# A change to a kernel

A Trainium2 kernel in raw Bass. Each change is traced through the code before it is run; then its result is given, and at the end why.

## The inputs

From the reference program:

~~~python
D_MODEL = 1024
BATCH = 1
SEQ = 256
DEPTH = 2
CHUNK = 64
N_A_LAYERS = DEPTH // 2
N_B_LAYERS = DEPTH - N_A_LAYERS
A_HEADS = 8
A_KEY_DIM = 128
A_VAL_DIM = D_MODEL // A_HEADS
A_FORGET_DIM = A_HEADS * A_KEY_DIM
A_IN_DIM = 2 * A_FORGET_DIM + 2 * D_MODEL
B_HEADS = 16
B_HEAD_DIM = D_MODEL // B_HEADS
B_DIM = B_HEADS * B_HEAD_DIM
B_PAST_CHUNKS = 8
B_BAND = (B_PAST_CHUNKS + 1) * CHUNK
REL_CLIP = 256
N_REL = REL_CLIP + CHUNK
FFN_DIM = -(-8 * D_MODEL // (3 * 256)) * 256
NORM_EPS = 1e-6
N_MOD = 6
MASK_VALUE = -1e30
MIN_FORGET = 1e-30
DEPTH_2 = 1
MEM_LEN = 256
EPS = 1e-6
HEAD_DIM = 64
ATTN_WIDTH = D_MODEL // 2
ATTN_Q_HEADS = ATTN_WIDTH // HEAD_DIM
ATTN_KV_HEADS = 2
ATTN_REP = ATTN_Q_HEADS // ATTN_KV_HEADS
KV_WIDTH = ATTN_KV_HEADS * HEAD_DIM
WINDOW = 128
ATTN_BLOCK = 128
SGU_WIDTH = D_MODEL - ATTN_WIDTH
SGU_GROUP_DIM = 64
SGU_GROUPS = SGU_WIDTH // SGU_GROUP_DIM
SGU_CHUNK = 128
IN_WIDTH = ATTN_WIDTH + 2 * KV_WIDTH + 2 * SGU_WIDTH
X_HEADS = 4
def setup_inputs(seed=0):
    out = dict(first_inputs(seed))
    for name, value in second_inputs(seed + 1).items():
        if name != "x":
            out[name + "_2"] = value
    return out
def setup_inputs(seed=0):
    import zlib
    import numpy as np
    out = dict(_drawn_inputs(seed))
    spreads = {}
    factors = {'norm_mix': 2.833,
     'a_out_norm': 3.177,
     'kv_norm': 8.0,
     'q_norm_2': 2.971,
     'attn_sinks_2': 3.686,
     'sgu_norm_2': 5.084,
     'norm_cross_2': 8.0,
     'norm_mem_2': 6.437,
     'cq_norm_2': 8.0,
     'ck_norm_2': 8.0,
     'norm_ffn_2': 8.0}
    for name, (base, spread) in spreads.items():
        noise = np.random.default_rng([zlib.crc32(name.encode()), seed]).standard_normal(out[name].shape)
        drawn = base * np.exp(spread * noise) if base else spread * noise
        out[name] = __import__('jax').numpy.asarray(drawn.astype(out[name].dtype))
    for name, factor in factors.items():
        out[name] = (out[name] * factor).astype(out[name].dtype)
    return out
~~~

## The kernel

This version passes the check below. Parts that the changes do not touch are left out, as marked.

~~~python
from contextlib import ExitStack
import concourse.bass as bass
from concourse import mybir
P = 128
ALU = mybir.AluOpType
ACT = mybir.ActivationFunctionType
F32 = mybir.dt.float32
F32R = mybir.dt.float32r
I32 = mybir.dt.int32
U8 = mybir.dt.uint8
AX = mybir.AxisListType.X
D = 1024
DC = D // P
T = 256
# ... lines 15 to 32 left out
NBUF = 4
LOOKAHEAD = NBUF - 1
# ... lines 35 to 39 left out
def table2():
    at = 0
    for name, rows in (("norm_mix", 16), ("norm_ffn", 16), ("a_lb", 8), ("kv_norm", 8), ("final_norm", 8),
                       ("norm_mix_2", 8), ("norm_cross_2", 8), ("norm_mem_2", 8), ("norm_ffn_2", 8),
# ... lines 44 to 50 left out
def plan():
    slots, pieces, jobs = [], [], {}
# ... lines 53 to 58 left out
        jobs[name] = [slot("gemv", matrix, 256 * i) for i in range(n)]
# ... lines 60 to 68 left out
    def extra(job, engine, n):
        jobs[job] = [bank_of({}, engine, True) for _ in range(n)]
    def piece(s, half, job, engine=None):
# ... lines 72 to 76 left out
        jobs.setdefault(job, []).append(p)
        return p
    def linear(job, matrix, first, n, engine):
        for i in range(n):
            s = slot("lin", matrix, first + 256 * i)
            for half in range(2):
                piece(s, half, job, engine)
# ... lines 84 to 117 left out
    for i in range(1, 8):
        job, first = (("zf", D), ("q", -D))[i // 4]
        linear(job, "a_in", first + 256 * i, 1, "act")
# ... lines 121 to 135 left out
    for i in range(12):
        job, matrix, first = (("kv_k", "kv", 0), ("kv_v", "kv", 0), ("b_q", "b_q", -2 * D))[i // 4]
        linear(job, matrix, first + 256 * i, 1, "act")
# ... lines 139 to 151 left out
    linear("out2", "out2", 0, 4, "dve")
    linear("cq", "cq", 0, 4, "act")
    linear("co", "co", 0, 4, "dve")
    return slots, pieces, jobs
def two_blocks(nc, x, c, mod_w, mod_b, norm_mix, norm_ffn, ffn_w_in, ffn_w_out, a_w_in, a_w_out, a_lb,
               a_out_norm, kv_norm, kv_mod_w, kv_mod_b, kv_w, b_w_q, b_w_o, b_rel_bias, final_norm, mem_2,
               norm_mix_2, w_in_2, q_norm_2, k_norm_2, attn_sinks_2, sgu_norm_2, sgu_w_2, sgu_b_2,
               out_norm_attn_2, out_norm_sgu_2, w_out_2, norm_cross_2, norm_mem_2, w_cq_2, w_ck_2, w_cv_2,
               cq_norm_2, ck_norm_2, w_co_2, norm_ffn_2, w_router_group_2, w_router_expert_2, w1_2, w3_2,
               w2_2, out):
    slots, pieces, jobs = plan()
    matrices = {"mod0": mod_w[0], "mod1": mod_w[1], "modkv": kv_mod_w, "a_in": a_w_in[0], "a_out": a_w_out[0],
                "ffn_in0": ffn_w_in[0], "ffn_in1": ffn_w_in[1], "ffn_out0": ffn_w_out[0],
                "ffn_out1": ffn_w_out[1], "kv": kv_w, "b_q": b_w_q[0], "b_o": b_w_o[0], "in2": w_in_2,
                "out2": w_out_2, "ck": w_ck_2, "cv": w_cv_2, "cq": w_cq_2, "co": w_co_2}
# ... lines 167 to 170 left out
    with ExitStack() as ctx:
# ... lines 172 to 176 left out
        arena = sb("arena", [P, ARENA])
# ... lines 178 to 217 left out
        def vec(name, i=0):
            return vec2[:, VEC[name] + i:VEC[name] + i + 1]
# ... lines 220 to 255 left out
        mem_tok, memT = part(15872, TB, D), part(17920, DC, T)
# ... lines 257 to 269 left out
        piece_done = sem("piece_done")
# ... lines 271 to 295 left out
        u_hi, u_lo = sem("u_hi"), sem("u_lo")
# ... lines 297 to 323 left out
        def wait_out(eng, p):
            eng.wait_ge(lin_out[p["engine"]], p["turn"])
# ... lines 326 to 332 left out
        ADDED = {"a_out": 1, "b_o": 2, "out2": 3, "co": 4}
# ... lines 334 to 358 left out
        LAST = {job: ps_[-1]["w"] for job, ps_ in jobs.items() if "w" in ps_[-1]}
        GATE, (HALF1,), (HALF0,) = jobs["w_gate"], jobs["w_half1"], jobs["w_half0"]
        xor_i = part(12288, 3, P)
        def pairs(job):
            return [jobs[job][n:n + 2] for n in range(0, len(jobs[job]), 2)]
# ... lines 364 to 369 left out
        HEADS = [("B", n) for n in range(HB)] + [("W", n) for n in range(HW)] + [("X", n) for n in range(HX)]
        FIRST = {"B": 0, "W": HB, "X": HB + HW}
        COUNT = {"B": HB, "W": HW, "X": HX}
# ... lines 373 to 381 left out
        def before_b(a):
            return (2 * min(a, HB) + 5 * min(max(a - FIRST["W"], 0), HW) + 3 * max(a - FIRST["X"], 0))
        def runs(kind):
            if kind == "X":
                return slice(0, 256), slice(256, 512), slice(0, 512)
            if kind == "W":
                return slice(0, 129), slice(129, 386), slice(1, 385)
            return slice(0, 128), slice(128, 384), slice(0, 384)
        def blocks(kind):
            if kind == "X":
                return [(0, 0), (128, 2), (256, 1), (384, 3)]
            off = 1 if kind == "W" else 0
            return [(off, 0), (off + 128, 1), (off + 256, 2)]
        def drains(kind, i):
            if kind == "X":
                return 12 + i
            return {"B": 0, "W": 8}[kind] + i // 2 if i % 2 == 1 else None
        def o_bank(kind, i):
            k = 12 + i if kind == "X" else {"B": 0, "W": 8}[kind] + i // 2
# ... lines 401 to 403 left out
        FILL = jobs["ck"] + jobs["cv"]
# ... lines 405 to 416 left out
        w_sq = sem("w_sq")
# ... lines 418 to 424 left out
        x_tp, x_tc = sem("x_tp"), sem("x_tc")
# ... lines 426 to 496 left out
        CROSS_DONE = jobs["co"][-1]["turn"]
# ... lines 498 to 506 left out
        def _(sp):
# ... lines 508 to 514 left out
            for s in slots:
                n = s["n"]
                if n == jobs["co"][0]["slot"]:
# ... lines 518 to 532 left out
            sp.wait_ge(lo_done, LAST["cq"] + 1)
            load_w1(1, 1)
            sp.wait_ge(lo_done, jobs["co"][3]["w"] + 1)
            load_w3(1, 1)
            sp.wait_ge(lo_done, LAST["co"] + 1)
            load_w2(1, 1)
            sp.wait_ge(piece_done, LAST["co"] + 1)
# ... lines 540 to 650 left out
        def _(act):
            split = [0]
            def hi_upto(w):
                while split[0] <= min(w, len(pieces) - 1):
                    p = pieces[split[0]]
                    act.wait_ge(slot_in[p["slot"] % RING], slot_use(p["slot"]))
                    if p["w"] >= NBUF:
                        act.wait_ge(piece_done, p["w"] - NBUF + 1)
                    act.activation(piece_buf(p, 0), piece_src(p), ACT.Copy).then_inc(hi_done, 1)
                    split[0] += 1
            def result(pair):
                for p in pair:
                    hi_upto(p["w"] + LOOKAHEAD)
                act.wait_ge(piece_done, pair[1]["w"] + 1)
            def gemv_rows(group):
                act.wait_ge(gemv_mm, 8 * group + 8)
                act.activation(gsb[:, group, :], gps(group), ACT.Copy).then_inc(gemv_sb, 1)
            def root(name):
                act.wait_ge(sum_done, STATS[name] + 1)
                act.activation(stat[:, 2:4], stps[:, 0:2], ACT.Sqrt, scale=1.0 / D, bias=EPS).then_inc(std_done, 1)
            def squares(name, src, written, job=None, third=None):
                for n, chunks in enumerate(CHUNKS):
                    if job and n < 4:
                        hi_upto(jobs[job][2 * n + 1]["w"] + LOOKAHEAD)
                    if third and n == 2:
                        hi_upto(third)
# ... lines 677 to 683 left out
            def added(job):
                return lambda n: ((h_first, ADDED[job]) if n == 3 else
                                  (lin_out["dve"], jobs[job][2 * min(n, 3)]["turn"]))
            def table_of(func, at=48):
                act.activation(stat[:, at:at + 1], ones[:, 0:1], func)
            def operand_hi(name, shift, after, order=range(DC)):
                if after is not None:
                    act.wait_ge(piece_done, after + 1)
                for n, c_ in enumerate(order):
                    act.wait_ge(scaled, 8 * SCALED[name] + n + 1)
                    bias = shift(c_) if shift else 0.0
                    act.activation(u[:, 0, c_, :], sq[:, c_, :], ACT.Identity, bias=bias).then_inc(u_hi, 1)
# ... lines 696 to 702 left out
            for name, src in (("norm_mix", norm_mix.rearrange("l (r p) -> (l r) p", p=P)),
# ... lines 704 to 709 left out
                              ("norm_mem_2", norm_mem_2.rearrange("(r p) -> r p", p=P)),
# ... lines 711 to 728 left out
            act.activation(gsb[:].rearrange("p a n -> p (a n)"), ps[:, 6, :], ACT.Copy).then_inc(rows_sb, 1)
            hi_upto(1)
# ... lines 731 to 737 left out
            for r in range(8):
# ... lines 739 to 741 left out
                if r < 4:
                    act.activation(vA[:, :, 256 * n:256 * (n + 1)], bank(pair), ACT.Copy).then_inc(lin_out["act"], 1)
                else:
                    act.activation(gA[:, 2 * n:2 * n + 2, :], bank(pair), ACT.Silu).then_inc(lin_out["act"], 1)
                if r == 3:
                    act.wait_ge(rows_mm, 1)
                    act.activation(gsb[:].rearrange("p a n -> p (a n)"), ps[:, 6, :], ACT.Copy).then_inc(rows_sb, 1)
# ... lines 749 to 751 left out
            for b in range(2):
                act.wait_ge(a_mm, 4 * 8 + b + 1)
                act.activation(attA[:, 4 * b:4 * b + 4, 1, :],
                               ps[:, b, :].rearrange("p (h t) -> p h t", h=4), ACT.Copy).then_inc(a_x, 1)
# ... lines 756 to 761 left out
            for hh in range(HA):
                act.wait_ge(a_g, hh + 1)
                act.activation(u[:, 0, hh, :], sq[:, hh, :], ACT.Copy).then_inc(a_hi, 1)
            hi_upto(jobs["a_out"][0]["w"] + LOOKAHEAD)
            def ffn_act(layer, name, shift, before):
                squares(name, h, added(before), before)
                root(name)
                operand_hi(name, shift, LAST[before])
                for i in range(FFI):
# ... lines 771 to 776 left out
                    for p in jobs[f"up{layer}_{i}"]:
                        hi_upto(p["w"] + LOOKAHEAD)
                    if i > 0:
                        for p in jobs[f"down{layer}_{i - 1}"]:
                            hi_upto(p["w"] + LOOKAHEAD - 1)
                    wait_out(act, jobs[f"up{layer}_{i}"][1])
                    if fi >= 2:
                        act.wait_ge(piece_done, jobs[f"down{(fi - 2) // FFI}_{(fi - 2) % FFI}"][1]["w"] + 1)
                    act.activation(hid[:, fi % 2, 0, :, :], hidden[:, i % 2, :, :], ACT.Copy).then_inc(f_hi, 1)
                    if (layer, i) in ((0, 4), (0, 8), (1, 9)):
                        act.wait_ge(rows_mm, 5 if layer == 1 else 1 + i // 4)
                        act.activation(gsb[:].rearrange("p a n -> p (a n)"), ps[:, 7, :], ACT.Copy)\
                           .then_inc(rows_sb, 1)
                hi_upto(LAST[f"down{layer}_{FFI - 1}"] + LOOKAHEAD - 1)
            ffn_act(0, "ffn0", lambda c_: mod[:, 24 + c_:25 + c_], "a_out")
            def attention_act(kind, hi_out, between=lambda i: None):
                first, n = FIRST[kind], COUNT[kind]
                r0, r1, every = runs(kind)
                def exps(i):
                    a = first + i
                    act.wait_ge(at_b, before_b(a + 1))
                    if i >= 2:
                        act.wait_ge(at_t, a - 1)
                    for m, r in enumerate((r0, r1)):
                        src = sc_sb[:, i % 2, r] if kind == "W" else ps[:, 2 + i % 2, r]
                        act.activation(pr_sb[:, i % 2, r], src, ACT.Exp,
                                       scale=q_rstd[:, 2 * i + m:2 * i + m + 1] if kind == "X" else 1.0,
                                       bias=small[:, 0, 2 * a + m:2 * a + m + 1],
                                       accum_out=small[:, 1, 2 * a + m:2 * a + m + 1]).then_inc(at_e, 1)
                def copy(i):
                    a = first + i
                    act.wait_ge(at_t, a + 1)
                    if i >= 2:
                        act.wait_ge(at_o, a - 1)
                    w = 128 * len(blocks(kind))
                    act.activation(pt_sb[:, i % 2, 0:w], ps[:, 4 + i % 2, 0:w], ACT.Copy).then_inc(at_pt, 1)
                def drain(i):
                    if drains(kind, i) is not None:
                        act.wait_ge(at_o, first + i + 1)
                        k, bank_ = o_bank(kind, i)
                        hi_out(i, bank_).then_inc(at_hi, 1)
                table_of(ACT.Exp)
                if kind == "X":
                    for i in range(n + 2):
                        if i < n:
                            exps(i)
                        if 1 <= i <= n:
                            copy(i - 1)
                        if i >= 2:
# ... lines 826 to 831 stand in the diff
                            exps(i)
                        if i >= 2:
                            copy(i - 2)
                    if j >= 2:
                        drain(2 * j - 3)
                    between(2 * j)
                    if j == n // 2:
                        drain(n - 1)
                    between(2 * j + 1)
            def kv_act():
                squares("kv", h, lambda n: (acc_done, CHUNKS[n].stop), third=jobs["kv_k"][2]["w"])
                root("kv")
                operand_hi("kv", lambda c_: mod[:, 48 + c_:49 + c_], LAST["up0_10"])
                for n, pair in enumerate(pairs("kv_k")):
                    result(pair)
                    act.activation(kB[:, 2 * n:2 * n + 2, :], bank(pair), ACT.Copy).then_inc(lin_out["act"], 1)
                    if n == 0:
# ... lines 849 to 853 left out
                        act.activation(stat[:, 52:54], stat[:, 50:52], ACT.Sqrt, scale=1.0 / D, bias=EPS)\
                           .then_inc(mem_std, 1)
                for n, pair in enumerate(pairs("kv_v")):
                    result(pair)
                    act.activation(vB[:, :, 256 * n:256 * (n + 1)], bank(pair), ACT.Copy).then_inc(lin_out["act"], 1)
            kv_act()
            operand_hi("mix1", lambda c_: mod[:, 64 + c_:65 + c_], LAST["kv_v"])
            def queries(pair):
                n = pairs("b_q").index(pair)
                result(pair)
                act.activation(qB[:, 2 * n:2 * n + 2, :], bank(pair), ACT.Copy, scale=0.125).then_inc(lin_out["act"], 1)
            queries(pairs("b_q")[0])
            act.wait_ge(rows_mm, 4)
            act.activation(late_rows, ps[:, 4:6, :], ACT.Copy).then_inc(rows_sb, 1)
            queries(pairs("b_q")[1])
            def amid_b(i):
                if i == 0:
                    hi_upto(jobs["b_q"][7]["w"])
                elif i in (1, 4):
                    queries(pairs("b_q")[2 if i == 1 else 3])
                elif i in (2, 3):
                    hi_upto(jobs["b_o"][2 * i - 3]["w"])
            def out_hi(i, o):
                if i == 1:
                    act.wait_ge(piece_done, LAST["b_q"] + 1)
                return act.activation(u[:, 0, i // 2, :], o[:, 0:T], ACT.Copy)
            drained = [0]
            def memory(i):
                hi_upto(min(FILL[0]["w"] + filled(min(i - 1, HW)) + 3, LAST["cv"] + 2))
                while 2 * drained[0] + 2 <= min(filled(min(i - 1, HW)), 14):
                    n, pair = drained[0], FILL[2 * drained[0]:2 * drained[0] + 2]
                    act.wait_ge(piece_done, pair[1]["w"] + 1)
                    if n < 4:
                        act.activation(key_sq[:, 2 * n:2 * n + 2, :], bank(pair), ACT.Square).then_inc(x_sq, 1)
                        act.activation(kX[:, 2 * n:2 * n + 2, :], bank(pair), ACT.Copy).then_inc(lin_out["act"], 1)
                    else:
                        m = n - 4
                        act.activation(vX[:, :, 256 * m:256 * (m + 1)], bank(pair), ACT.Copy)\
                            .then_inc(lin_out["act"], 1)
                    drained[0] += 1
            attention_act("B", out_hi, amid_b)
            hi_upto(jobs["b_o"][0]["w"] + LOOKAHEAD)
            ffn_act(1, "ffn1", lambda c_: mod[:, 88 + c_:89 + c_], "b_o")
            squares("mix_2", h, lambda n: (acc_done, 8 + CHUNKS[n].stop), third=jobs["in2"][2]["w"])
            root("mix_2")
            act.wait_ge(fin, 3)
            act.activation(stat[:, 14:16], stat[:, 12:14], ACT.Sqrt, scale=1.0 / D, bias=EPS).then_inc(fin, 1)
            operand_hi("mix_2", None, LAST["up1_10"])
            def in2_act():
                for n, pair in enumerate(pairs("in2")):
# ... lines 904 to 909 stand in the diff
                    if n == 3:
                        act.wait_ge(w_ss, 1)
                        act.activation(stat[:, 16:32], stps[:, 0:16], ACT.Sqrt, bias=64 * EPS).then_inc(w_std, 1)
                        act.activation(k_std, acc[:, 0, :], ACT.Sqrt, scale=1.0 / 64, bias=EPS).then_inc(w_std, 1)
                    if n < 2:
                        act.activation(sq[:, 2 * n:2 * n + 2, :], bank(pair), ACT.Square).then_inc(w_sq, 1)
                        act.activation(qW[:, 2 * n:2 * n + 2, :], bank(pair), ACT.Copy,
                                       scale=vec("q_norm_2")).then_inc(lin_out["act"], 1)
                    elif n == 2:
                        act.activation(sq[:, 4, :], bank(pair)[:, 0, :], ACT.Square).then_inc(w_sq, 1)
                        act.activation(k_raw, bank(pair)[:, 0, :], ACT.Copy)
                        act.activation(vW, bank(pair)[:, 1, :].rearrange("p (b n) -> p b n", b=TB),
                                       ACT.Copy).then_inc(lin_out["act"], 1)
                    elif n < 5:
                        act.activation(uW[:, 2 * n - 6:2 * n - 4, :], bank(pair), ACT.Gelu_apprx_tanh)\
                            .then_inc(lin_out["act"], 1)
# ... lines 926 to 938 stand in the diff
                    act.wait_ge(w_sq, 5)
                    act.activation(gst[:, 2:4], gst[:, 0:2], ACT.Sqrt, scale=1.0 / 512, bias=EPS).then_inc(w_std, 1)
                    table_of(ACT.Exp)
                elif i == 4:
                    wait_out(act, GATE[1])
                    act.wait_ge(u_lo, 8 * OPERANDS["mem"] + 8)
                    act.activation(sq[:, 4:8, :], mix[:, 4:8, :], ACT.Square).then_inc(w_sq, 1)
                elif i == 7:
                    act.wait_ge(at_hi, 10)
                    act.activation(sq[:, 0:2, :], mix[:, 0:2, :], ACT.Square).then_inc(w_sq, 1)
                elif i == 8:
                    table_of(ACT.Sqrt)
                elif i == 9:
# ... lines 952 to 954 left out
                    act.activation(half_std[:, 0, :], lin[HALF0["out"] % 2][:, 0, :], ACT.Sqrt, scale=1.0 / 512,
                                   bias=EPS).then_inc(lin_out["act"], 1)
                memory(i)
                if i == 6:
                    act.wait_ge(w_ss, 2)
                    act.activation(half_std[:, 1, :], lin[HALF1["out"] % 2][:, 0, :], ACT.Sqrt, scale=1.0 / 512,
                                   bias=EPS).then_inc(lin_out["act"], 1)
            attention_act("W", lambda i, o: act.activation(mix[:, i // 2, :], o[:, 0:T], ACT.Copy), between_w)
            assert drained[0] == 7
            operand_hi("mixed", None, LAST["cv"], MIXED)
            act.activation(vX[:, :, 768:D], bank(FILL[14:16]), ACT.Copy).then_inc(lin_out["act"], 1)
            act.wait_ge(x_ss, 1)
            act.activation(x_rstd, acc[:, 0:4, :], ACT.Sqrt, scale=1.0 / 256, bias=EPS).then_inc(x_std, 1)
            squares("cross", h, added("out2"), "out2")
            root("cross")
            operand_hi("cross", None, LAST["out2"])
            def head_queries(n):
# ... lines 972 to 976 left out
                for m in range(2):
                    ins = act.activation(qX[:, 2 * n + m, :], bank(pair)[:, m, :], ACT.Copy,
                                         scale=vec("cq_norm_2", m))
# ... lines 980 to 984 left out
            def between_x(i):
                if i == 0:
                    head_queries(3)
                elif i == 1:
# ... lines 989 to 991 left out
                    hi_upto(jobs["co"][3]["w"])
# ... lines 993 to 998 left out
            attention_act("X", lambda i, o: act.activation(
                u[:, 0, 2 * i:2 * i + 2, :], o.rearrange("p (c t) -> p c t", c=2), ACT.Copy), between_x)
            squares("moe", h, added("co"), "co")
# ... lines 1002 to 1006 left out
            for b in range(TB):
                act.wait_ge(m_tok, b + 1)
                act.activation(
                    hn_tok[:, b, :].rearrange("p (k c q) -> p k c q", k=DC, c=DC),
                    ps[:, 2 + 2 * b:4 + 2 * b, :].rearrange("p j (c k q) -> p k (j c) q", c=DC // 2, k=DC), ACT.Copy)\
# ... lines 1012 to 1014 left out
            def expert_act(n, k):
# ... lines 1016 to 1018 left out
                act.activation(tt, ps[:, 1, 0:256], ACT.Copy).then_inc(m_tc, 1)
                act.wait_ge(m_y, n + 1)
                for j in range(2):
                    act.activation(y_sb[64 * k:64 * k + 64, 512 * j:512 * (j + 1)], ps[64 * j:64 * j + 64, 6, :],
                                   ACT.Copy).then_inc(m_yc, 1)
            def results_hi(n, pair):
                act.wait_ge(m_gr, pair + 1)
                act.wait_ge(m_yc, 2 * n + 2)
                act.activation(y_split[:, 0, :], y_sb, ACT.Copy, scale=slot_gate).then_inc(m_yh, 1)
# ... lines 1028 to 1035 left out
            act.activation(tt, ps[:, 1, 0:256], ACT.Copy).then_inc(m_tc, 1)
            for half, (done, count) in enumerate(((y_half, 1), (m_y, NE))):
                act.wait_ge(done, count)
                act.activation(y_sb[64:128, 512 * half:512 * half + 256], ps[0:64, 6 + half, 0:256], ACT.Copy)\
# ... lines 1040 to 1048 left out
            for j, done in enumerate((half_all, m_all)):
                act.wait_ge(done, 1)
                act.activation(hn_tok[:, 0, 512 * j:512 * (j + 1)], ps[:, 2 + j, :], ACT.Copy).then_inc(out_act, 1)
# ... lines 1052 to 1055 left out
        def _(dve):
            split = [0]
            def lo_upto(w):
                while split[0] <= min(w, len(pieces) - 1):
                    p = pieces[split[0]]
                    dve.wait_ge(hi_done, p["w"] + 1)
                    dve.tensor_tensor(piece_buf(p, 1), piece_src(p), piece_buf(p, 0).bitcast(F32),
                                      ALU.subtract).then_inc(lo_done, 1)
                    split[0] += 1
            def result(pair):
                for p in pair:
                    lo_upto(p["w"] + LOOKAHEAD)
                dve.wait_ge(piece_done, pair[1]["w"] + 1)
# ... lines 1069 to 1089 left out
            def operand(name, src, gains, shift, order=range(DC)):
# ... lines 1091 to 1093 left out
                for n in range(DC + 1):
# ... lines 1095 to 1098 left out
                    if name == "mix0" and n == 1:
                        lo_upto(1)
# ... lines 1101 to 1103 left out
                    dve.wait_ge(u_hi, 8 * i + n)
# ... lines 1105 to 1121 left out
                                                       op0=ALU.mult, op1=ALU.add)
                    ins.then_inc(rows_done if j == s["depth"] - 1 else rows_half, 1)
            def add_gated(job, gate):
                for n, pair in enumerate(pairs(job)):
                    result(pair)
                    for m in range(2):
                        c_ = 2 * n + m
                        ins = dve.scalar_tensor_tensor(out=h[:, c_, :], in0=bank(pair)[:, m, :],
                                                       scalar=gate(c_) if gate else 1.0, in1=h[:, c_, :],
                                                       op0=ALU.mult, op1=ALU.add)
# ... lines 1132 to 1137 stand in the diff
            si, ti, xi = (xor_i[:, n, :] for n in range(3))
            dve.tensor_tensor(xi.bitcast(I32), si.bitcast(I32), ti.bitcast(I32), ALU.bitwise_xor).then_inc(mask_made, 1)
            dve.tensor_tensor(si, ti.bitcast(I32), si.bitcast(I32), ALU.is_lt).then_inc(mask_made, 1)
            dve.wait_ge(mask_made, 2)
            dve.tensor_copy(ti, xi.bitcast(I32)).then_inc(mask_made, 1)
            dve.wait_ge(mask_made, 3)
            dve.scalar_tensor_tensor(out=xi, in0=si, scalar=1000.0, in1=ti, op0=ALU.mult, op1=ALU.add).then_inc(mask_made, 1)
            dve.wait_ge(mask_made, 4)
            dve.tensor_scalar(masks[:, 0, :], xi, 0.0, None, ALU.is_equal).then_inc(mask_made, 1)
            for n, H in enumerate(LEVELS):
# ... lines 1148 to 1182 left out
            for n, p in enumerate(jobs["zf"]):
                lo_upto(p["w"] + LOOKAHEAD)
# ... lines 1185 to 1193 left out
            for n, p in enumerate(jobs["q"]):
                lo_upto(p["w"] + LOOKAHEAD)
# ... lines 1196 to 1228 left out
            for r in range(8):
                if r < 7:
                    for p in jobs[("v" if r < 4 else "g") + str(r)]:
                        lo_upto(p["w"] + LOOKAHEAD)
                select(r)
                if r < 7:
                    lo_upto(jobs[("v" if r + 1 < 4 else "g") + str(r + 1)][0]["w"] + LOOKAHEAD)
# ... lines 1236 to 1238 left out
            for p in jobs["g7"]:
                lo_upto(p["w"] + LOOKAHEAD)
            wait_out(dve, jobs["g7"][-1])
            for n in range(4):
                two = slice(2 * n, 2 * n + 2)
                dve.wait_ge(a_sq, n + 1)
                dve.scalar_tensor_tensor(out=qA[:, two, :], in0=acc[:, two, :], scalar=vec("a_out_norm"),
# ... lines 1246 to 1266 left out
            def ffn_dve(layer, name, gains, shift, gate, between=lambda i: None):
                lo_upto(jobs[f"gate{layer}_0"][0]["w"] + LOOKAHEAD - 1)
                norm_rstd(name)
                operand(name, h, gains, shift)
                for i in range(FFI):
                    fi = layer * FFI + i
                    for p in jobs[f"gate{layer}_{i}"]:
                        lo_upto(p["w"] + LOOKAHEAD)
# ... lines 1275 to 1281 left out
                    if i > 0:
                        for p in jobs[f"down{layer}_{i - 1}"]:
                            lo_upto(p["w"] + LOOKAHEAD - 1)
                    between(i)
# ... lines 1286 to 1294 left out
                lo_upto(LAST[f"down{layer}_{FFI - 1}"] + LOOKAHEAD - 1)
                for c_ in range(DC):
                    if c_ % 4 < 2:
                        dve.wait_ge(acc_bank, 2 * layer + c_ // 4 + 1)
                    else:
                        dve.wait_ge(piece_done, jobs[f"down{layer}_{FFI - 1}"][c_ // 4]["w"] + 1)
# ... lines 1301 to 1317 left out
                dve.wait_ge(gemv_col, 6)
                dve.tensor_tensor(mod[:, 80:104], modps[:, 80:104], vec1[:, 80:104], ALU.add).then_inc(mod_done, 1)
                dve.wait_ge(mod_done, 11)
                dve.scalar_tensor_tensor(out=gain[:, 4, :], in0=mod[:, 96:96 + DC], scalar=1.0,
                                         in1=vec2[:, VEC["norm_ffn"] + DC:VEC["norm_ffn"] + 2 * DC],
                                         op0=ALU.add, op1=ALU.mult).then_inc(mod_done, 1)
            def last_gate():
                dve.wait_ge(gemv_col, 7)
                dve.tensor_tensor(mod[:, 104:112], modps[:, 104:112], vec1[:, 104:112], ALU.add).then_inc(mod_done, 1)
                dve.wait_ge(mod_done, 13)
# ... lines 1328 to 1334 stand in the diff
                    a, at = first + i, before_b(first + i)
                    if i >= 2:
                        dve.wait_ge(at_e, 2 * (a - 1))
                    src, maxima = ps[:, 2 + i % 2, :], small[:, 0, 2 * a:2 * a + 2]
                    if kind == "W":
                        dve.tensor_copy(sc_sb[:, i % 2, 0:386:385],
                                        sinks[:, i:i + 1].to_broadcast([P, 2])).then_inc(at_b, 1)
                    dve.wait_ge(at_s, a + 1)
                    if kind == "X" and i == 2:
                        dve.wait_ge(x_std, 3)
                        dve.reciprocal(q_rstd[:, 4:8], stat[:, 20:24]).then_inc(x_rs, 1)
                        dve.wait_ge(x_rs, 6)
                    if kind == "W":
                        for m, (c0, c1) in enumerate(((0, P), (P, 3 * P))):
                            dve.scalar_tensor_tensor(out=sc_sb[:, i % 2, 1 + c0:1 + c1], in0=src[:, c0:c1],
                                                     scalar=q_rstd[:, 2 * i + m:2 * i + m + 1],
                                                     in1=winmask[:, c0 // P:c1 // P, :].rearrange("p b k -> p (b k)"),
                                                     op0=ALU.mult, op1=ALU.add).then_inc(at_b, 1)
                        dve.wait_ge(at_b, at + 3)
                        src = sc_sb[:, i % 2, :]
                    for m, r in enumerate((r0, r1)):
                        dve.tensor_reduce(out=maxima[:, m:m + 1], in_=src[:, r], axis=AX, op=ALU.max,
                                          negate=True).then_inc(at_b, 1)
                    if kind == "X":
                        dve.wait_ge(at_b, at + 2)
                        dve.tensor_tensor(maxima, maxima, q_rstd[:, 2 * i:2 * i + 2], ALU.mult).then_inc(at_b, 1)
                def probs(i):
                    a = first + i
                    dve.wait_ge(at_e, 2 * a + 2)
                    dve.reciprocal(small[:, 2, 2 * a:2 * a + 2], small[:, 1, 2 * a:2 * a + 2]).then_inc(at_p, 1)
                    dve.wait_ge(at_p, 3 * a + 1)
                    for m, r in enumerate((r0, r1)):
                        dve.tensor_scalar(pr_sb[:, i % 2, r], pr_sb[:, i % 2, r],
                                          small[:, 2, 2 * a + m:2 * a + m + 1], None, ALU.mult).then_inc(at_p, 1)
                def drain(i):
                    if lo_out and drains(kind, i) is not None:
                        k, bank_ = o_bank(kind, i)
                        dve.wait_ge(at_hi, k + 1)
                        lo_out(i, bank_).then_inc(at_lo, 1)
# ... lines 1374 to 1387 stand in the diff
                    if j < n // 2:
                        scores(2 * j)
                        scores(2 * j + 1)
                        probs(2 * j)
                        probs(2 * j + 1)
                    if j >= 2:
                        drain(2 * j - 3)
                    between(2 * j)
                    if j == n // 2:
                        drain(n - 1)
                    between(2 * j + 1)
            lo_upto(jobs["kv_k"][0]["w"] + LOOKAHEAD - 1)
            norm_rstd("kv")
            operand("kv", h, lambda c_: gain[:, 2, c_:c_ + 1], lambda c_: mod[:, 48 + c_:49 + c_])
            def splits(job):
                for n, p in enumerate(jobs[job]):
                    lo_upto(p["w"])
                    if job == "kv_k" and n == 3:
                        weighted_rows(jobs[f"rows_ffn{FFI - 1}"][1])
                    slot_no = ("kv_k", "kv_v", "b_q").index(job) * 4 + n // 2
# ... lines 1408 to 1424 left out
            lo_upto(LAST["kv_v"] + 2)
            for c_ in range(DC):
                dve.wait_ge(u_hi, 8 * OPERANDS["mix1"] + c_ + 1)
# ... lines 1428 to 1430 left out
            for b in range(2):
                dve.wait_ge(x_tp, b + 1)
                dve.tensor_copy(memT[:, 4 * b:4 * b + 4, :], acc[:, 4 * b:4 * b + 4, :]).then_inc(x_tc, 1)
            lo_upto(jobs["b_q"][1]["w"])
            lo_upto(jobs["b_q"][6]["w"])
            last_gains()
            def amid_b(i):
                if i == 0:
                    lo_upto(jobs["b_q"][7]["w"])
                elif i in (2, 3):
                    lo_upto(jobs["b_o"][2 * i - 3]["w"])
            attention_dve("B", lambda i, o: dve.tensor_tensor(
                u[:, 1, i // 2, :], o[:, 0:T], u[:, 0, i // 2, :].bitcast(F32), ALU.subtract), amid_b)
            def key_norm(i):
                if i < 4:
                    if i == 0:
                        dve.wait_ge(x_std, 1)
                    dve.reciprocal(x_rstd[:, i, :], x_rstd[:, i, :]).then_inc(x_rs, 1)
                elif i < 6:
                    m = i - 4
                    dve.wait_ge(x_rs, 4)
                    dve.scalar_tensor_tensor(out=kX[:, m::2, :], in0=kX[:, m::2, :], scalar=vec("ck_norm_2", m),
                                             in1=x_rstd, op0=ALU.mult, op1=ALU.mult).then_inc(x_n, 1)
# ... lines 1454 to 1457 left out
            lo_upto(jobs["in2"][0]["w"] + LOOKAHEAD - 1)
# ... lines 1459 to 1461 left out
            for c_ in range(DC):
                dve.scalar_tensor_tensor(out=h[:, c_, :], in0=h[:, c_, :], scalar=vec("final_norm", c_),
                                         in1=ps[:, 4, 0:T], op0=ALU.mult, op1=ALU.mult).then_inc(res_done, 1)
            lo_upto(jobs["in2"][7]["w"])
            for b in range(2):
                dve.wait_ge(w_tp, b + 1)
                dve.tensor_copy(wT[:, 4 * b:4 * b + 4, :], ps[:, 2 + b, :].rearrange("p (g i) -> p g i", g=4))\
                    .then_inc(w_tc, 1)
            lo_upto(jobs["in2"][9]["w"] + LOOKAHEAD)
            dve.wait_ge(w_std, 1)
            dve.reciprocal(q_rstd, stat[:, 16:32]).then_inc(w_n, 1)
            dve.wait_ge(w_std, 2)
            dve.reciprocal(k_std, k_std).then_inc(w_rs, 1)
            wait_out(dve, jobs["in2"][5])
# ... lines 1476 to 1493 stand in the diff
                    dve.wait_ge(w_ld, 64)
                    dve.tensor_copy(two_rows.rearrange("r (k o) -> r k o", k=2),
                                    ident[0:2, 0:2].rearrange("r (k o) -> r k o", o=1).to_broadcast([2, 2, 64]))\
                       .then_inc(w_n, 1)
                    for b in range(TB):
                        dve.scalar_tensor_tensor(out=gn[:, b, :], in0=gW[:, b, :], scalar=gst[:, 4 + b:5 + b],
                                                 in1=gain_bc, op0=ALU.mult, op1=ALU.mult).then_inc(w_n, 1)
                elif i == 2:
                    for b in range(2):
                        dve.wait_ge(w_s, b + 1)
# ... lines 1504 to 1508 left out
                elif i == 8:
                    dve.wait_ge(w_rs, 3)
                    wait_out(dve, GATE[1])
                    for c_ in MIXED[0:4]:
                        dve.scalar_tensor_tensor(out=sq[:, c_, :], in0=mix[:, c_, :], scalar=vec("out_norm_sgu_2", c_ - 4),
                                                 in1=half_std[:, 1, :], op0=ALU.mult, op1=ALU.mult).then_inc(scaled, 1)
                lo_upto(min(FILL[0]["w"] + filled(min(i - 1, HW)) + 3, LAST["cv"] + 2))
                if i == 9:
                    wait_out(dve, HALF0)
                    dve.reciprocal(half_std[:, 0, :], half_std[:, 0, :]).then_inc(w_rs, 1)
                    dve.wait_ge(w_rs, 4)
                    dve.wait_ge(at_hi, 12)
# ... lines 1521 to 1527 stand in the diff
                   .then_inc(u_lo, 1)
            add_gated("out2", None)
            norm_rstd("cross")
# ... lines 1531 to 1544 stand in the diff
                dve.scalar_tensor_tensor(out=sq[:, c_, :], in0=h[:, c_, :], scalar=vec("norm_ffn_2", c_), in1=rbc,
                                         op0=ALU.mult, op1=ALU.mult).then_inc(m_hn, 1)
            steps = [0]
            def step(*several):
                for ins in several:
                    ins.then_inc(route, 1)
                steps[0] += len(several)
                dve.wait_ge(route, steps[0])
            def first_max(values, width, one_hot, t_, at):
                numbers = number_100[:, 0:width]
# ... lines 1555 to 1687 left out
        def _(pe):
            col = [0]
            def linear(p, by_token=False, order=range(DC)):
# ... lines 1691 to 1704 left out
                mm.then_inc(piece_done, 1)
            def linear_part(p, some):
# ... lines 1707 to 1712 left out
                if some[-1] == DC - 1:
                    mm.then_inc(piece_done, 1)
            def linear_pair(pair, arriving, order=range(DC)):
# ... lines 1716 to 1719 left out
                for at, k in enumerate(order):
                    pe.wait_ge(arriving[0], arriving[1] + at + 1)
                    for p in pair:
# ... lines 1723 to 1726 left out
                        if at == DC - 1:
                            mm.then_inc(piece_done, 1)
            def linears(job, arriving, order=range(DC)):
                linear_pair(job[0:2], arriving, order)
                for p in job[2:]:
                    linear(p, order=order)
            def linear_tokens(pair):
# ... lines 1734 to 1745 left out
                mm.then_inc(piece_done, 2)
# ... lines 1747 to 1805 left out
            def project(job, name, arriving, order=range(DC), follows=None):
                for n, pair in enumerate(pairs(job)):
# ... lines 1808 to 1915 left out
            def ffn_pe(layer, name, follows):
                spread(name)
                warm(jobs[f"gate{layer}_0"], 4)
                for i in range(FFI + 1):
# ... lines 1920 to 1924 left out
                    if i > 0:
                        fi = layer * FFI + i - 1
                        pe.wait_ge(f_lo, fi + 1)
                        for p in jobs[f"down{layer}_{i - 1}"]:
# ... lines 1929 to 1944 left out
                            mm.then_inc(piece_done, 1)
# ... lines 1946 to 1957 left out
            def attention_pe(kind, keys, queries, values, chunks, bias=None, between=lambda i: None,
                             arriving=lambda i: None):
                first, n = FIRST[kind], COUNT[kind]
                def scores(i):
                    a = first + i
                    if i >= 2:
                        pe.wait_ge(at_e, 2 * (a - 1))
                    arriving(i)
                    o = ps[:, 2 + i % 2, :]
                    for block_ in range(TB):
                        for k in range(chunks):
                            mm = pe.matmul(o[:, T * block_:T * (block_ + 1)], queries(i, k)[:, P * block_:P * (block_ + 1)],
                                           keys(i, k), start=(k == 0), stop=(k == chunks - 1))
                    mm.then_inc(at_s, 1)
# ... lines 1972 to 1993 left out
                def scores_two(i):
                    a = first + i
                    o = [ps[:, 2 + m, :] for m in range(2)]
                    for m in range(2):
                        if i >= 2 and kind == "W":
# ... lines 1999 to 2011 left out
                def outputs_two(i):
# ... lines 2013 to 2015 left out
                    if k - {"B": 0, "W": 8}[kind] >= 2:
# ... lines 2017 to 2025 left out
                if kind != "X":
                    scores_two(0)
                    between(-1)
                    for i in range(n + 1):
# ... lines 2030 to 2035 left out
                        between(i)
                    return
                scores(0)
                scores(1)
                between(-1)
                for i in range(n + 1):
                    if i < n:
                        turn_(i)
                    if i + 2 < n:
                        scores(i + 2)
                    if i >= 1:
                        outputs(i - 1)
                    between(i)
# ... lines 2049 to 2070 left out
            pe.wait_ge(x_tc, 2)
# ... lines 2072 to 2077 left out
            def memory(i):
                for n in range(filled(i - 1) if i >= 0 else 0, filled(i)):
                    if n == 0:
                        linear_pair(FILL[0:2], (u_lo, 8 * OPERANDS["mem"]))
                    elif 2 <= n < 8:
                        linear(FILL[n])
                    elif n >= 8 and n % 2 == 0:
                        linear_tokens(FILL[n:n + 2])
            def out_chunk(c_, n, job="b_o"):
                pair = pairs(job)[n]
# ... lines 2088 to 2090 left out
                pe.wait_ge(at_lo, c_ + 1 if job == "b_o" else HB // 2 + c_ // 2 + 1)
                for p in pair:
# ... lines 2093 to 2096 left out
                    if c_ == DC - 1:
                        mm.then_inc(piece_done, 1)
# ... lines 2099 to 2164 left out
            def between_w(i):
# ... lines 2166 to 2205 left out
            attention_pe("W", lambda i, k: kdup[64 * (i % 2):64 * (i % 2) + 64, i // 4, :],
                         lambda i, k: half(qW, i), lambda i, b, m: vW[:, b, 64 * (i // 4):64 * (i // 4) + 64], 1,
                         between=between_w)
            project("out2", "cross", (u_lo, 56), MIXED, jobs["cq"])
# ... lines 2210 to 2218 left out
            def head_out(hh):
                for n in range(2):
                    for c_ in (2 * hh, 2 * hh + 1):
                        out_chunk(c_, n, "co")
# ... lines 2223 to 2239 left out
            attention_pe("X", lambda i, k: kX[:, 2 * i + k, :], lambda i, k: qX[:, 2 * i + k, :],
                         lambda i, b, m: vX[:, b, T * i + P * m:T * i + P * (m + 1)], 2,
                         between=between_x, arriving=lambda i: wait_out(pe, jobs["cq"][2 * i + 1]))
            head_out(HX - 1)
            for n in (2, 3):
                for p in pairs("co")[n]:
                    linear(p)
                sums("moe", [0, 1] if n == 2 else [2])
            warm(jobs["co"][4:], 3)
            sums("moe", [3])
            warm(jobs["co"][4:], 1)
            spread("moe")
            warm(jobs["co"][4:], 2)
# ... lines 2253 to 2398 left out
_INPUTS = ["x", "c", "mod_w", "mod_b", "norm_mix", "norm_ffn", "ffn_w_in", "ffn_w_out", "a_w_in", "a_w_out",
# ... lines 2400 to 2402 left out
           "norm_cross_2", "norm_mem_2", "w_cq_2", "w_ck_2", "w_cv_2", "cq_norm_2", "ck_norm_2", "w_co_2",
# ... lines 2404 to 2419 left out
~~~

## The check

Each version is built for the chip and then run in the instruction-level simulator with its race detector on. The run must end, and the outputs must be finite and agree with the reference within bounds. A version can fail by a data race, a semaphore race, a deadlock, NaN or inf, wrong values, a read of memory that it has not written, or a refusal by the build. The simulator fills memory that was never written with NaN and refuses most reads of bytes that still belong to an earlier tile.

## Change 1, to the kernel above

~~~diff
--- before.py
+++ after.py
@@ -826,6 +826,17 @@
                             drain(i - 2)
                         between(i)
                     return
+                if kind == "W":
+                    for i in range(n + 3):
+                        if i < n:
+                            exps(i)
+                        if 2 <= i < n + 2:
+                            copy(i - 2)
+                        if i >= 4 and i % 2 == 0:
+                            drain(i - 3)
+                        if i >= 1:
+                            between(i - 1)
+                    return
                 for j in range(n // 2 + 1):
                     for i in (2 * j, 2 * j + 1):
                         if i < n:
@@ -904,6 +915,8 @@
                     if n == 6:
                         act.wait_ge(w_dup, 1)
                         act.activation(kdup, acc[:, 0:2, :], ACT.Copy).then_inc(w_dc, 1)
+                        hi_upto(pair[0]["w"] + LOOKAHEAD)
+                        memory_hi(pair[1]["w"])
                     result(pair)
                     if n == 0:
                         act.wait_ge(u_lo, 48)
@@ -926,13 +939,17 @@
                     else:
                         m = n - 5
                         act.activation(gW[:, :, 256 * m:256 * (m + 1)], bank(pair), ACT.Gelu_apprx_tanh).then_inc(lin_out["act"], 1)
+            def memory_hi(after):
+                act.wait_ge(piece_done, after + 1)
+                act.wait_ge(x_tc, 2)
+                for c_ in range(DC):
+                    act.activation(u[:, 0, c_, :], memT[:, c_, :], ACT.Copy, scale=vec("norm_mem_2", c_))\
+                        .then_inc(u_hi, 1)
             in2_act()
-            wait_out(act, jobs["in2"][-1])
-            act.wait_ge(x_tc, 2)
-            for c_ in range(DC):
-                act.activation(u[:, 0, c_, :], memT[:, c_, :], ACT.Copy, scale=vec("norm_mem_2", c_)).then_inc(u_hi, 1)
             def between_w(i):
                 if i == 0:
+                    hi_upto(FILL[3]["w"])
+                    wait_out(act, jobs["in2"][-1])
                     for b in range(TB):
                         act.activation(gn[:, b, :], gW[:, b, :], ACT.Square, accum_out=gst[:, b:b + 1])\
                             .then_inc(w_sq, 1)
@@ -1132,6 +1149,8 @@
                         if n == 3 and m == 0:
                             ins.then_inc(h_first, 1)
                     ins.then_inc(lin_out["dve"], 1)
+                    if job == "out2" and n < 3:
+                        key_norm(n)
                     if job == "a_out" and n < 2:
                         weighted_rows(jobs["rows_out"][n])
             dve.wait_ge(const_done, 6)
@@ -1328,7 +1347,7 @@
             dve.wait_ge(mod_done, 4)
             ffn_dve(0, "ffn0", lambda c_: gain[:, 1, c_:c_ + 1], lambda c_: mod[:, 24 + c_:25 + c_],
                     lambda c_: mod[:, 40 + c_:41 + c_], lambda i: new_gains() if i == FFI - 1 else None)
-            def attention_dve(kind, lo_out, between=lambda i: None):
+            def attention_dve(kind, lo_out, between=lambda i: None, split_first=lambda: None):
                 first, n = FIRST[kind], COUNT[kind]
                 r0, r1, every = runs(kind)
                 def scores(i):
@@ -1374,14 +1393,28 @@
                 if kind == "X":
                     scores(0)
                     for i in range(n + 2):
-                        if i == 1:
+                        if i in (1, 2):
                             probs(i)
                         if i + 1 < n:
                             scores(i + 1)
-                        if i < n and i != 1:
+                        if i < n and i not in (1, 2):
                             probs(i)
                         if i >= 2:
                             drain(i - 2)
+                        between(i)
+                    return
+                if kind == "W":
+                    for j in range(n // 2):
+                        scores(2 * j)
+                        scores(2 * j + 1)
+                        if j == 0:
+                            split_first()
+                        probs(2 * j)
+                        if j > 0:
+                            between(2 * j - 1)
+                        probs(2 * j + 1)
+                        between(2 * j)
+                    for i in (n - 1, n, n + 1):
                         between(i)
                     return
                 for j in range(n // 2 + 1):
@@ -1476,18 +1509,19 @@
             dve.wait_ge(w_rs, 1)
             dve.scalar_tensor_tensor(out=kW, in0=k_raw, scalar=vec("k_norm_2"), in1=k_std,
                                      op0=ALU.mult, op1=ALU.mult).then_inc(w_n, 1)
-            lo_upto(LAST["in2"] + LOOKAHEAD)
+            lo_upto(FILL[1]["w"])
             dve.wait_ge(x_tc, 2)
             for c_ in range(DC):
                 dve.wait_ge(u_hi, 8 * OPERANDS["mem"] + c_ + 1)
                 dve.scalar_tensor_tensor(out=u[:, 1, c_, :], in0=memT[:, c_, :], scalar=vec("norm_mem_2", c_),
                                          in1=u[:, 0, c_, :].bitcast(F32), op0=ALU.mult, op1=ALU.subtract)\
                    .then_inc(u_lo, 1)
-            wait_out(dve, jobs["in2"][-1])
             dve.wait_ge(w_ms, 8)
             dve.wait_ge(w_n, 2)
             def between_w(i):
                 if i == 0:
+                    lo_upto(FILL[3]["w"])
+                    wait_out(dve, jobs["in2"][-1])
                     dve.wait_ge(w_std, 3)
                     dve.reciprocal(gst[:, 4:6], gst[:, 2:4]).then_inc(w_rs, 1)
                     dve.wait_ge(w_rs, 2)
@@ -1521,7 +1555,7 @@
                     for c_ in MIXED[4:8]:
                         dve.scalar_tensor_tensor(out=sq[:, c_, :], in0=mix[:, c_, :], scalar=vec("out_norm_attn_2", c_),
                                                  in1=half_std[:, 0, :], op0=ALU.mult, op1=ALU.mult).then_inc(scaled, 1)
-            attention_dve("W", None, between_w)
+            attention_dve("W", None, between_w, lambda: lo_upto(FILL[2]["w"]))
             for n, c_ in enumerate(MIXED):
                 dve.wait_ge(u_hi, 8 * OPERANDS["mixed"] + n + 1)
                 dve.tensor_tensor(u[:, 1, c_, :], sq[:, c_, :], u[:, 0, c_, :].bitcast(F32), ALU.subtract)\
@@ -1531,14 +1565,15 @@
             operand("cross", h, lambda c_: vec("norm_cross_2", c_), None)
             for n, p in enumerate(jobs["cq"][:6]):
                 lo_upto(p["w"] + LOOKAHEAD)
-                key_norm(n)
+                if n < 3:
+                    key_norm(3 + n)
             dve.wait_ge(x_std, 2)
             dve.reciprocal(q_rstd[:, 0:4], stat[:, 16:20]).then_inc(x_rs, 1)
             dve.wait_ge(x_rs, 5)
             attention_dve("X", lambda i, o: dve.tensor_tensor(
                 u[:, 1, 2 * i:2 * i + 2, :], o.rearrange("p (c t) -> p c t", c=2),
                 u[:, 0, 2 * i:2 * i + 2, :].bitcast(F32), ALU.subtract),
-                lambda i: lo_upto(jobs["co"][(1, 3)[i]]["w"]) if i < 2 else None)
+                lambda i: lo_upto(jobs["co"][1 + i]["w"]) if i < 3 else None)
             add_gated("co", None)
             norm_rstd("moe")
             for c_ in range(DC):
~~~

### Trace

1. The diff, hunk by hunk.
- `attention_act`, W: new loop over `range(n + 3)`, touching `at_e`, `at_pt`, `at_hi`, `mix` and the `between` order.
- `in2_act` at n == 6: an extra `hi_upto`, then `memory_hi`, which writes `u[:, 0]` and increments `u_hi` before pair 6 is drained.
- The old block after `in2_act()` is removed. `wait_out(act, in2[-1])` moves to `between_w(0)`, beside `hi_upto(FILL[3])`.
- `add_gated`: `key_norm(0..2)` inside "out2".
- `attention_dve`: `split_first` parameter, X order of `probs(2)`, new W loop.
- DVE before W: `lo_upto(FILL[1])` replaces `LAST["in2"] + LOOKAHEAD`; `wait_out` moves to `between_w(0)`.
- `split_first` supplies FILL[2].
- "cq": `key_norm(3 + n)` for n < 3. X: `co[1 + i]` for i < 3.

2. Act W loop, n = 8. Old order: exps 0,1; between 0,1; exps 2, copy 0, exps 3, copy 1; between 2,3; and so on. New: exps 0; exps 1, between 0; exps 2, copy 0, between 1; exps 3, copy 1, between 2; exps 4, copy 2, drain 1, between 3; i = 6: exps 6, copy 4, drain 3, between 5; i = 8: copy 6, drain 5, between 7; i = 9: copy 7, between 8; i = 10: drain 7, between 9. Each of exps 0..7, copy 0..7, drains 1,3,5,7 and between 0..9 occurs once. `between_w(7)` waits `at_hi` 10, which is 8 B drains plus W drains 1 and 3, both issued earlier. The Sqrt table at 8 follows exps(7). The counts hold.

3. DVE W loop. j = 0: scores 0,1, split_first, probs 0, probs 1, between 0. j = 1: scores 2,3, probs 2, between 1, probs 3, between 2. j = 3: scores 6,7, probs 6, between 5, probs 7, between 6. Then 7, 8, 9. `at_b` and `at_p` still rise in head order, so the constants `before_b(a)` and `3 * a + 1` keep their meaning. `scores(i)` waits `at_e` >= 2(a-1), so exps(i-2) has finished with `sc_sb[:, i % 2]`; that guard is unchanged.

4. Can the delayed odd `between` calls form a cycle? DVE `between(1)` now follows scores(3), which needs PE scores 3, and those come before PE `between(1)`. That PE call needs low halves up to filled(1)-1. DVE `between(0)` gives filled(-1)+3. With at most two pieces per step, filled(1) is at most filled(-1)+4, so index filled(-1)+3 is enough. For the middle trip, DVE `between(2)` gives filled(1)+3 = filled(3)-1, which is just enough. The body of `filled` is left out, so the step of two is not confirmed.

5. Act side of the same question. `between(1)` follows exps(2), which needs PE scores 2, issued before PE `between(0)`. Its pieces are split by act `between(0)`, which has `hi_upto(FILL[3])` and filled(-1)+3. Splitting index filled(i-1)+3 waits for piece filled(i-1)-1, which belongs to PE `between(i-1)` or an earlier call. Act `between(2)` thus waits for PE `between(0)`, which needs DVE `between(0)`, already past. Bank drains in act `between(i)` wait for pieces up to filled(i-1)-1, not for those that PE `between(i)` adds. No cycle appears.

6. Start of W: does PE `between(-1)` starve? It uses `linear_pair(FILL[0:2])` and `u_lo`. Low halves 0 and 1 come from `lo_upto(FILL[1])` before the loop. FILL[2] comes only after scores(1). If `filled(-1)` exceeded 2 this would hang; the explicit split of FILL[1], then FILL[2], then FILL[3] fits a value of 2, but the line is left out.

7. `memory_hi` before the last drain. "in2" has 1792/256 = 7 pairs, 14 pieces; let L be the last. The wait is `piece_done` >= L+1. Piece L needs its low half. DVE had `lo_upto(in2[9] + 3)` = L-1, then waits `w_std` 1 and 2 (act n = 3) and `in2[5]` (n = 2), then runs `lo_upto(FILL[1])` = L+2. That needs `hi_done` L+3, and the added `hi_upto(pair[0]["w"] + LOOKAHEAD)` = L-1+3 = L+2 runs before `memory_hi`. Splitting L+2 waits for `piece_done` >= L-1, whose low halves exist. The old DVE target L+3 would need a high half that act splits only after `memory_hi`; the new target avoids that loop. `w_dup` precedes it and rests on `kW`, which DVE writes before `lo_upto`. There is no hang.

8. Is `u` free? PE finished reading `u` for in2 at `piece_done` L+1; DVE's reads of `u[:, 0]` for mix_2 finished by `u_lo` 48, awaited at n == 0. `u[:, 1]` is written after `u_hi`, which carries that ordering onward. `x_tc` 2 covers `memT`. `memory_hi` is defined before `in2_act()` is called.

9. The moved `wait_out(dve, in2[-1])`. Every act write except the `gW` drain of pair 6 precedes the `u_hi` increments DVE awaits. `gW` is first read in `between_w(0)` on both engines, after their moved waits. `sc_sb` and `gW` are live together in the old code too (`gn` is built during W), so `scores(0)` does not need that drain. PE reuses pair 6's PSUM bank by its turn; the linear wait line is left out, but the counter `lin_out` still rises in the same sequence.

10. `key_norm(0)` inside out2 waits `x_std` 1. Act issues that Sqrt before `squares("cross", ...)` splits later out2 pieces, and `result(pair 0)` on DVE needs high halves up to out2[4], split in `squares`. So `x_std` never depends on the out2 adds. Calls 0,1,2 in out2, then 3,4,5 in cq: `x_rs` reaches 4 before call 4 waits for it, and 5 with `q_rstd`. All six calls run once.

11. X order: scores 0; scores 1, probs 0; probs 1, scores 2; probs 2, scores 3, drain 0; probs 3, drain 1; drains 2, 3. probs(2) needs exps(2), hence scores(2) and turn 0, both earlier. The `x_rs` 6 wait in scores(2) is unchanged. `co[3]`'s low half now comes after drain 0; PE's scores(3) is issued in its iteration 1, and head_out(0) needs drain 0 anyway, so no circular wait follows.

12. Earlier W drains write `mix[:, 0..2]` sooner. The regions of `mix` are left out; no printed line shows an aliasing reader. `o_bank` reuse only becomes easier.

13. The riskiest new access is `memory_hi` writing `u[:, 0]` ahead of pair 6's drain; `act.wait_ge(piece_done, after + 1)` and the preceding `hi_upto` close it. The remaining doubt is the tight margin of step 4 and the unseen `filled` and `mix` lines. The forecast is a pass.

Verdict before the run: it passes the check (chance of passing: 77 in 100).

### Result

The version passed the check. It also gave the right result on a Trainium2 chip.

## Why change 1 passed

A near version failed with a data race:

~~~text
RaceCondition: Single-core race (core 0)
READ(arena) without proper synchronization with prior op WRITE(arena) which is Activation instruction #506, but this READ is only synchronized with Activation instructions through #504.
Prior Instruction I-1872 : ACT Activation wait:S[piece_done]>=218 out=[dt.float32@arena_set+16384:[[32256, 128], [512, 2], [1, 256]]] in=[dt.float32@ps_set:[[4096, 128], [1, 512]], 0, 1, 0] func=ActivationFunctionType.Gelu_apprx_tanh  update:S[lin_out_act]++1
[cut]
~~~

From that version to this one:

~~~diff
--- before.py
+++ after.py
@@ -950,4 +950,5 @@
                 if i == 0:
                     hi_upto(FILL[3]["w"])
+                    wait_out(act, jobs["in2"][-1])
                     for b in range(TB):
                         act.activation(gn[:, b, :], gW[:, b, :], ACT.Square, accum_out=gst[:, b:b + 1])\
~~~

The change issues `memory_hi` inside `in2_act` before pair 6 of "in2" is drained. The drain that writes the second half of `gW` remains the last Scalar write of `in2_act`, and the `u_hi` increments now come before it. The first Scalar read of that half is the Square in `between_w(0)`, on the same engine. What orders the read is `wait_out(act, jobs["in2"][-1])`, moved to just before the loop over `TB`. `hi_upto(FILL[3]["w"])` waits on slots and `piece_done`, not on this drain.

The near version lacks exactly that line. Its message names a Gelu_apprx_tanh activation that waits for `piece_done` 218, writes two runs of 256 in `arena` and increments `lin_out_act`. This is the form of the `gW` drain, likely pair 6. The reader is not printed in full; it is likely the Square. It was synchronized only through Activation #504, while the write is #506.

The rule comes from the message: a read must be synchronized with the earlier write, even on one engine. In the kernel before the change, the same wait stood directly after `in2_act()`. The Vector engine's read of `gW` keeps its own moved `wait_out`.

The early write of `u[:, 0]` is safe because `memory_hi` waits for the last "in2" piece, and Scalar has already waited for `u_lo` 48. The added `hi_upto` supplies high halves up to FILL[1] first, so the Vector engine's splits up to that piece need not wait for `memory_hi`.

The trace in hindsight. The forecast was right. Step 9 decided it: it found that the pair 6 drain of `gW` falls outside the order `u_hi` gives, and that both engines read `gW` only after their moved waits. Step 13 put the main risk on `u[:, 0]`; the near run shows the Scalar wait before the `gW` read was also essential. Some statements do not hold, though none changes the verdict. Step 6 says that a `filled(-1)` above 2 would hang, but the Tensor engine issues `scores_two(0)` before `between(-1)`, so the Vector engine's scores(1) and the split of FILL[2] behind it do not wait for `between(-1)`. Step 7 says that the new target avoids a loop, but with the old target the low half of L is still split before the wait for the high half of L+3, so piece L completes, `memory_hi` goes on and the high half follows: a delay, not a loop. Step 9 says that only the `gW` drain comes after the `u_hi` increments, but the split of L+3 in `result(pair)` does too; it is ordered by `hi_done`. Steps 4 and 6 rested on the unprinted body of `filled`, step 7 on the unprinted producer of `w_dup`, step 9 on the linear wait line, and step 12 on the regions of `mix`. The pass settles in the simulator that none of these deadlocks or races here; the chip run gave the right result.

To carry over. When other work is moved ahead of the last drain of a buffer, check that the first reader, even on the engine that wrote it, is still ordered after that drain, here by a wait on its own counter, because increments issued before the drain do not cover it.
